# Modulated transformer block with S5 scan, Fourier mixing and routed experts

A Trainium2 kernel in raw Bass, and a series of changes to it. Each change is traced through the code, then its result is given.

The kernel runs one block over 256 tokens: an S5 state-space mixer, a Fourier mixer, and a 32-expert feed-forward network with routing, between modulated norms. Each engine has its own hand-written instruction stream, and semaphores are the only order between the streams. Most early TensorEngine results pass through jobs over five PSUM banks: `claim` waits for the bank's earlier jobs to be drained, `bank_full` announces a filled job, and `drained` frees the bank. Inside an engine, `link` raises a chain semaphore and waits for it, so that dependent instructions follow completed ones. In the expert loop six weight tiles in `ring` are refilled by DMA while the TensorEngine, ScalarE and the vector engine hand each round along through semaphores that count rounds.

## The inputs

The reference program's inputs, by name, type and shape:

~~~text
x_prompt: float32 [1, 128, 1024]
x_sample: float32 [1, 128, 1024]
c: float32 [1, 1024]
state_s5_re: float32 [1, 1, 2, 48, 64]
state_s5_im: float32 [1, 1, 2, 48, 64]
c_ctx: float32 [1024]
w_ada: float32 [1, 1024, 6144]
b_ada: float32 [1, 6144]
norm1_g: float32 [1, 1024]
w_in: float32 [1, 1024, 1024]
s5_lam_re: float32 [1, 2, 48, 64]
s5_lam_im: float32 [1, 2, 48, 64]
s5_log_dt: float32 [1, 2, 48]
s5_b_re: float32 [1, 2, 48, 64, 16]
s5_b_im: float32 [1, 2, 48, 64, 16]
s5_c_re: float32 [1, 2, 48, 16, 64]
s5_c_im: float32 [1, 2, 48, 16, 64]
s5_d: float32 [1, 768]
s5_w_glu: float32 [1, 768, 768]
w_fnet: float32 [1, 4, 64, 64]
w_out: float32 [1, 1024, 1024]
norm2_g: float32 [1, 1024]
w_router: float32 [1, 1024, 32]
b_router: float32 [1, 32]
w_gate: float32 [1, 32, 1024, 1024]
b_gate: float32 [1, 32, 1024]
w_up: float32 [1, 32, 1024, 1024]
b_up: float32 [1, 32, 1024]
w_down: float32 [1, 32, 1024, 1024]
b_down: float32 [1, 32, 1024]
norm_f_g: float32 [1024]
~~~

## The kernel

This version passes the check below. Parts that the changes do not touch are left out, as marked.

~~~python
import math
from contextlib import ExitStack
import numpy as np
import concourse.bass as bass
from concourse import mybir
F32 = mybir.dt.float32
BF16 = mybir.dt.bfloat16
I32 = mybir.dt.int32
ALU = mybir.AluOpType
ACT = mybir.ActivationFunctionType
AX = mybir.AxisListType
P = 128
D = 1024
L = 128
KD = D // P
CH = 4
NC = L // CH
G = 48
NP = G // 2
HS = 16
ST = 64
DS5 = G * HS
NCT = DS5 // P
TC = 2 * NC
NE = 32
SL_ = 64
NR = NE + 4 * 2 * L // SL_
NRT = NR + 1
HALF = 512
MODW = 256
EPS = 1e-6
TWO_PI = 2.0 * math.pi
C1 = 6.28125
C2 = float(np.float32(np.round((TWO_PI - C1) * 2.0 ** 20) / 2.0 ** 20))
C3 = TWO_PI - C1 - C2
ROUND_MAGIC = 1.5 * 2.0 ** 23
_C = {}
_w = 0
for _n, _k in (("ident", P), ("ones", P), ("ssel", P), ("triu", P), ("cosL", P), ("sinL", P),
               ("ccbd", P), ("nscbd", P), ("wfbd", 2 * P), ("iota", 256), ("eye", NE)):
    _C[_n] = (_w, _w + _k)
    _w += _k
CW = _w
def constant_tile():
    t = np.zeros((P, CW), np.float32)
    def put(name, a):
        t[:a.shape[0], _C[name][0]:_C[name][0] + a.shape[1]] = a
# ... lines 48 to 65 left out
    put("iota", np.tile(np.arange(256.0), (P, 1)))
    put("eye", np.tile(np.eye(NE), (4, 1)))
    return t
def position_table():
    t = np.arange(L)
    q = D // 4
    omega = (np.float32(1.0) / np.float32(10000.0) ** (np.arange(q, dtype=np.float32) / np.float32(q))).astype(np.float32)
    def emb(p):
        a = p.astype(np.float32)[:, None] * omega[None]
        return np.concatenate([np.sin(a), np.cos(a)], -1)
    return np.concatenate([emb(t // 64), emb(t % 64)], -1).astype(np.float32)
def build(nc, cst_d, pos_d, x_prompt, x_sample, c_lat, st_re, st_im, c_ctx, w_ada, b_ada, norm1_g, w_in,
          lam_re, lam_im, log_dt, b_re, b_im, c_re, c_im, d_skip, w_glu, w_fnet, w_out, norm2_g,
# ... lines 79 to 81 left out
    with ctx:
        BASE = 16512
        SLOT = 4 * D * 4
        RING = BASE
        E_OFF = RING + 3 * SLOT
        W_OFF = RING + 6 * SLOT
        R_OFF = W_OFF + 8 * D * 4
        top = [0]
        def at(name, off, shape, dt=F32):
            n = int(np.prod(shape[1:])) * (2 if dt == BF16 else 4)
            top[0] = max(top[0], off + n)
            return nc.alloc_sbuf_tensor_at(name, shape, dt, offset=off)
        ring = [at(f"ring{i}", RING + i * SLOT, [P, 4, D]) for i in range(6)]
        natB = at("natB", RING, [96, 2 * ST, HS])
        natC = at("natC", RING + 8192, [96, HS, 2, ST])
        ca = at("ca", E_OFF, [P, 2, 2, 5, HS, NP])
        U = at("U", E_OFF + 30720, [P, G, TC])
        DU = at("DU", E_OFF + 30720 + 12288, [P, NP, TC])
        gm = [at(f"gm{d}", E_OFF + 30720 + d * 12288, [P, 2, CH, HS, NP]) for d in range(2)]
        Bt = at("Bt", W_OFF + 6144, [P, HS, 96])
        Ct = at("Ct", W_OFF + 12288, [P, HS, 96])
        h_tok = at("h_tok", W_OFF + 18432, [P, 2, D])
        bbx = [at(f"bbx{d}", (W_OFF + 26624, E_OFF + 30720)[d], [P, NP, 2, 2, HS]) for d in range(2)]
        uc = at("uc", W_OFF, [64, G, 2, CH, HS])
        SL = at("SL", W_OFF, [P, 2, 2, NC + 1, G])
        ufT = at("ufT", W_OFF + 26624, [P, 2, 2, L])
        Zs = at("Zs", W_OFF + 28672, [P, 2, 2, 256])
        wout = at("wout", W_OFF, [P, KD, D])
        GT = at("GT", R_OFF, [P, G, P])
        Zg = at("Zg", R_OFF, [P, NP, TC])
# ... lines 112 to 114 left out
        h2 = at("h2", R_OFF, [P, 2, D])
        bdn = at("bdn", R_OFF + 8192, [NE, D])
        braw = at("braw", R_OFF + 12288, [96, 2, D])
        MISC = R_OFF + 20480
        T_OFF = R_OFF + 24576
        T = at("T", T_OFF, [P, NP, CH * HS])
        bias3 = at("bias3", T_OFF, [96, 2, D], BF16)
        wrt = at("wrt", T_OFF + 4096, [P, KD, NE])
        G_OFF = T_OFF + 6144
        tmpg = at("tmpg", G_OFF, [P, CH, HS, NP])
        KK = at("KK", G_OFF, [P, 6, 7 * HS])
        tmpc = at("tmpc", G_OFF + 6144, [P, 5, HS, NP])
        SM = G_OFF + 6144 + 7680
        wglu = at("wglu", G_OFF, [P, NCT, DS5])
        X_OFF = G_OFF + 18432
        x_tok = at("x_tok", X_OFF, [P, 2, D])
        mod = at("mod", X_OFF + 8192, [P, 6 * MODW])
        HT_OFF = X_OFF + 8192 + 6144
        hT = at("hT", HT_OFF, [P, KD, 256])
        ycT = at("ycT", HT_OFF, [P, KD, 256])
        CO = HT_OFF + 8192
# ... lines 136 to 152 left out
        def C(name, rows=slice(None)):
            a, b = _C[name]
            return cst[rows, a:b]
        PT = at("PT", SM, [P, 288])
# ... lines 157 to 168 left out
        XT = at("XT", G_OFF + 2048, [P, 4, P])
# ... lines 170 to 194 left out
        ps = ctx.enter_context(nc.psum_tensor("ps", [P, 8, HALF], F32))
        kd_dram = nc.dram_tensor("k_windows", [G * HS, 7 * HS], F32, kind="Internal").ap()
        S = {}
        def sem(name):
            if name not in S:
                S[name] = ctx.enter_context(nc.semaphore(name))
            return S[name]
        NB = 5
        STAGES = (("params", 1), ("B", 4), ("Cc", 4), ("gt0", 6), ("gt1", 6), ("m12", 1),
# ... lines 204 to 213 left out
        def bank(stage, i=0):
            return ps[:, (first[stage] + i) % NB, :]
        def claim(pe, stage, i=0):
            n = first[stage] + i
            if n >= NB:
                pe.wait_ge(bank_drained[n % NB], n // NB)
            return ps[:, n % NB, :]
        def filled(eng, stage, i=0):
            eng.wait_ge(bank_full, first[stage] + i + 1)
            return ps[:, (first[stage] + i) % NB, :]
        def drained(ins, stage, i=0):
            ins.then_inc(bank_drained[(first[stage] + i) % NB], 1)
        OUT = [[ps[:, 2 * tau + dh, :] for dh in range(2)] for tau in range(2)]
# ... lines 227 to 231 left out
        early_used = [sem(f"early_used{i}") for i in range(3)]
        def early_wait(eng, unit):
            n = early_id[unit]
            eng.wait_ge(early_in[n % 3], 16 * (n // 3 + (1 if n % 3 else 2)))
            return ring[n % 3]
        def early_release(ins, unit):
            ins.then_inc(early_used[early_id[unit] % 3], 1)
        block = ctx.enter_context(nc.Block())
        def tok_rows(j, s):
            b = (j % 2) * 64 + s * 32
            return slice(b, b + 32), j // 2
        W6 = [(w_gate, 0), (w_gate, 1), (w_up, 0), (w_up, 1), (w_down, 0), (w_down, 1)]
        UNITS = ("g0", "g1", "u0", "u1", "d0", "d1")
        unit_in = [sem(f"expert_{u}_in") for u in UNITS]
        unit_used = [sem(f"expert_{u}_used") for u in UNITS]
        def halves(w, e, b):
            return w[0, e].rearrange("(b k p) c -> b p k c", b=2, p=P)[b]
        @block.sync
        def _(sp):
            def load(dst, src, s):
                sp.dma_start(dst, src).then_inc(sem(s), 16)
# ... lines 253 to 264 left out
            for half, t in ((0, c_re), (1, c_im)):
                for g2 in range(2):
                    sp.dma_start(natC[half * G:(half + 1) * G, :, g2, :],
                                 t.rearrange("a d (k g) h p -> g (a d k) h p", g=2)[g2]).then_inc(sem("natC_in"), 16)
            for j in range(CH):
                for s, t in ((0, x_prompt), (1, x_sample)):
# ... lines 271 to 296 left out
            for i in range(3):
                last = max(n for n in early_id.values() if n % 3 == i)
                sp.wait_ge(early_used[i], last // 3 + 1)
                sp.dma_start(ring[i][:, :, :], halves(W6[i][0], 0, W6[i][1])).then_inc(unit_in[i], 16)
            sp.wait_ge(sem("s5_read"), 1)
            sp.wait_ge(sem("du_dead"), 6)
            load(wout[:, :, :], w_out[0].rearrange("(k p) c -> p k c", p=P), "wout_in")
            for i in range(3, 6):
                sp.dma_start(ring[i][:, :, :], halves(W6[i][0], 0, W6[i][1])).then_inc(unit_in[i], 16)
            load(wrt[:, :, :], w_router[0].rearrange("(k p) e -> p k e", p=P), "route_in")
            sp.wait_ge(sem("x2_ready"), 4)
            sp.wait_ge(sem("ss_ready"), 4)
            load(brt[:, :], b_router, "route_in")
            load(bdn[:, :], b_down[0], "route_in")
            for n in range(3):
                for i, t in ((0, b_gate), (1, b_up)):
# ... lines 313 to 317 left out
            with sp.Fori(1, NE) as e:
                done = sp.value_load(tbl[0:1, bass.ds(e + (2 * NRT + 1), 1)], min_val=1, max_val=NR)
                for i in range(6):
                    sp.wait_ge(unit_used[i], done)
                    w = W6[i][0][0].rearrange("e (b k p) c -> e b p k c", b=2, p=P)
                    sp.dma_start(ring[i][:, :, :],
                                 w[bass.ds(e, 1), W6[i][1]].rearrange("e p k c -> (e p) k c")).then_inc(unit_in[i], 16)
            sp.wait_ge(sem("y_ready"), 2)
# ... lines 326 to 331 left out
        def scan(eng, link, d):
            tp, tq = scan_p[:, d], scan_q[:, d]
            ar = a4r[:, d * NP:(d + 1) * NP].unsqueeze(2).broadcast_to([P, NP, 2])
            ar2 = ar.unsqueeze(1).broadcast_to([P, 2, NP, 2])
            ai2 = a4i[:, :, d * NP:(d + 1) * NP].unsqueeze(3).broadcast_to([P, 2, NP, 2])
            v = lambda a: a.rearrange("p r (k s) -> p r k s", s=2)
            for step in range(NC):
                prev, cur = (step, step + 1) if d == 0 else (NC - step, NC - 1 - step)
                xp, xc = SL[:, :, d, prev, :], SL[:, :, d, cur, :]
                xs = SL[:, ::-1, d, prev, :]
                link(eng.tensor_tensor(v(tp), ar2, v(xp), ALU.mult))
                link(eng.tensor_tensor(v(tq), ai2, v(xs), ALU.mult))
                link(eng.tensor_tensor(tp, tp, tq, ALU.add))
                link(eng.tensor_tensor(xc, xc, tp, ALU.add))
        def loc_out(copy, b, kb, r):
            for d in range(2):
                o = SL[:, r, d, 1 - d:1 - d + NC, 8 * kb:8 * kb + 8].rearrange("p c x -> p x c")
                ins = copy(o, b[:, d * 256:(d + 1) * 256].rearrange("p (x c) -> p x c", c=NC))
            return ins
        def twice(b):
            return b.rearrange("p (g h) -> p g h", h=HS).unsqueeze(2).broadcast_to([64, 24, 2, HS])
        def zc_view(i):
            return zc[:, :, P * i:P * (i + 1)].rearrange("p j (g h) -> p g j h", h=HS)
        @block.gpsimd
        def _(pool):
            n = [0]
            def link(ins):
                n[0] += 1
                ins.then_inc(sem("pool_chain"), 1)
                pool.wait_ge(sem("pool_chain"), n[0])
            pool.memset(mod[:, :], 0.0).then_inc(sem("cleared"), 1)
            pool.memset(gains[:, :, :], 0.0).then_inc(sem("cleared"), 1)
            pool.memset(bbx[0][:, :, :, :, :], 0.0).then_inc(sem("cleared"), 1)
            pool.memset(cs[:, :], 0.0).then_inc(sem("cleared"), 1)
            pool.wait_ge(sem("small_in"), 16 * 8)
            pool.tensor_copy(natT[:, :, :], rawT[:, :].unsqueeze(2).broadcast_to([G, 2, ST])).then_inc(sem("nat_rep"), 1)
            pool.tensor_copy(natD[:, :, :, :], rawD[:, :, :].unsqueeze(2).broadcast_to([NP, 2, CH, HS]))\
                .then_inc(sem("nat_rep"), 1)
            pool.wait_ge(sem("nat_rep"), 2)
            pool.wait_ge(sem("x_in"), 16 * 8)
            pool.wait_ge(sem("pos_in"), 16 * 4)
            for j in range(CH):
                rows, tau = tok_rows(j, 1)
                pool.tensor_tensor(x_tok[rows, tau, :], x_tok[rows, tau, :], h_tok[rows, tau, :], ALU.add)\
                    .then_inc(sem("pos_added"), 1)
                pool.wait_ge(sem("pos_added"), j + 1)
            pool.wait_ge(sem("powers"), 2)
            pool.wait_ge(sem("Ct_ready"), 4)
            for d in range(2):
                step = slice(None) if d == 0 else slice(None, None, -1)
                ar, ai = (Ap[:, r, step, d * NP:(d + 1) * NP].unsqueeze(2).broadcast_to([P, 5, HS, NP]) for r in range(2))
                cr, ci = (Ct[:, :, r * G + d * NP:r * G + (d + 1) * NP].unsqueeze(1).broadcast_to([P, 5, HS, NP])
                          for r in range(2))
                re, im = ca[:, d, 0], ca[:, d, 1]
                link(pool.tensor_tensor(re, cr, ar, ALU.mult))
                link(pool.tensor_tensor(tmpc[:, :, :, :], ci, ai, ALU.mult))
                link(pool.tensor_tensor(re, re, tmpc[:, :, :, :], ALU.subtract))
                link(pool.tensor_tensor(im, cr, ai, ALU.mult))
                link(pool.tensor_tensor(tmpc[:, :, :, :], ci, ar, ALU.mult))
                link(pool.tensor_tensor(tmpc[:, :, :, :], im, tmpc[:, :, :, :], ALU.add))
                link(pool.tensor_scalar(im, tmpc[:, :, :, :], -1.0, None, ALU.mult))
                pool.sem_inc(sem("ca_ready"), 1)
            pool.wait_ge(sem("windows"), 2)
            pool.dma_start(kd_dram.rearrange("(b r) c -> r b c", r=P), KK[:, :, :]).then_inc(sem("kd_out"), 16)
            pool.wait_ge(sem("kd_out"), 16)
            win = kd_dram.rearrange("(k g h) c -> g h k c", g=2, h=HS)
            for g2 in range(2):
                for j in range(CH):
                    r0 = 64 * g2 + 16 * j
                    pool.dma_start(T[r0:r0 + 16, :, :], win[g2, :, :, (3 - j) * HS:(7 - j) * HS])\
                        .then_inc(sem("T_in"), 16)
            pool.wait_ge(sem("U_ready"), 6)
            for g2 in range(2):
                rows = slice(64 * g2, 64 * g2 + 64)
                pool.tensor_tensor(DU[rows, :, :], U[rows, g2::2, :],
                                   dcol[rows, :].unsqueeze(2).broadcast_to([64, NP, TC]), ALU.mult)\
                    .then_inc(sem("du_ready"), 1)
                pool.wait_ge(sem("du_ready"), g2 + 1)
            pool.wait_ge(sem("loc_ready_act"), 6)
            pool.wait_ge(sem("loc_ready_dve"), 6)
            pool.wait_ge(sem("init_ready"), 1)
            scan(pool, link, 1)
            pool.sem_inc(sem("scan_pool"), 1)
            pool.wait_ge(sem("braw_in"), 16 * 6)
            pool.wait_ge(sem("y_filled"), 1)
            pool.wait_ge(sem("glu_filled"), 1)
            link(pool.tensor_copy(bias3[:, :, :], braw[:, :, :]))
# ... lines 419 to 424 left out
        def _(pe):
            ident = C("ident")
            def tr(out, src, last=None):
                k = src.shape[0]
                return pe.transpose(out, src, ident[0:k, 0:k])
            def full(ins):
                ins.then_inc(bank_full, 1)
            pe.wait_ge(sem("cst_in"), 16)
            pe.wait_ge(sem("small_in"), 16 * 8)
            pe.wait_ge(sem("nat_rep"), 2)
            b = claim(pe, "params")
            tr(b[:, 0:96], natL[:, :])
# ... lines 437 to 468 left out
            def gt_tables(d):
                pe.wait_ge(sem("gm_ready"), d + 1)
                g = gm[d][:, :, :, :, :].rearrange("p r j h k -> p (r j h) k")
                for i in range(6):
                    b = claim(pe, f"gt{d}", i)
                    for n in range(4):
                        ins = tr(b[:, n * P:(n + 1) * P], g[:, :, 4 * i + n])
                    full(ins)
            def spread(stage, rows):
                for q in range(4):
                    b = claim(pe, stage, q)
                    full(pe.matmul(b[:, 0:MODW], C("ssel", slice(32 * q, 32 * q + 32)), rows[32 * q:32 * q + 32, :],
                                   start=True, stop=True))
# ... lines 482 to 495 left out
            def turn_tokens(stage, src, ready):
                pe.wait_ge(sem(ready), 8)
                for i in range(4):
                    b = claim(pe, stage, i)
                    for k in range(2):
                        for tau in range(2):
                            ins = tr(b[:, k * 256 + tau * P:k * 256 + (tau + 1) * P],
                                     src[:, tau, (2 * i + k) * P:(2 * i + k + 1) * P])
                    full(ins)
# ... lines 505 to 653 left out
            for tau in range(2):
                o = b[:, tau * NE:(tau + 1) * NE]
                pe.matmul(o, C("ones", slice(0, 1)), brt[:, :], start=True, stop=False)
                for k in range(KD):
                    ins = pe.matmul(o, hT[:, k, tau * P:(tau + 1) * P], wrt[:, k, :], start=False, stop=(k == KD - 1))
            full(ins)
            pe.wait_ge(sem("mask_ready"), 1)
            b = claim(pe, "rk")
            pe.matmul(b[:, 0:NE], C("triu"), gt[:, 0, :], start=True, stop=True)
            pe.matmul(b[:, NE:2 * NE], C("ones"), gt[:, 0, :], start=True, stop=False)
            pe.matmul(b[:, NE:2 * NE], C("triu"), gt[:, 1, :], start=False, stop=True)
            for tau in range(2):
                ins = pe.matmul(b[0:NE, 64:65], gt[:, tau, :], C("ones")[:, 0:1], start=(tau == 0), stop=(tau == 1))
            full(ins)
            pe.wait_ge(sem("rounds_ready"), 1)
            b = claim(pe, "cu")
            full(pe.matmul(b[0:NE, 0:1], C("triu", slice(0, NE))[:, 0:NE], cnt[:, 1:2], start=True, stop=True))
            pe.wait_ge(sem("cmp_ready"), 1)
            b = claim(pe, "tb")
            pe.matmul(b[0:1, 0:NRT], C("ones", slice(0, NE))[:, 0:1], cmp[:, 0:NRT], start=True, stop=True)
            pe.matmul(b[0:1, NRT:2 * NRT], cnt[:, 1:2], cmp[:, 0:NRT], start=True, stop=True)
            pe.matmul(b[0:1, 2 * NRT:2 * NRT + 1], cnt[:, 1:2], C("ones", slice(0, NE))[:, 0:1], start=True, stop=True)
            full(pe.matmul(b[0:1, 2 * NRT + 1:2 * NRT + 1 + NE], cnt[:, 1:2], C("triu", slice(0, NE))[:, 0:NE],
                           start=True, stop=True))
            pe.wait_ge(sem("comb_ready"), 1)
            b = claim(pe, "cb")
            for tau in range(2):
                ins = tr(b[0:NE, tau * P:(tau + 1) * P], comb[:, tau, :])
            full(ins)
            pe.wait_ge(sem("combT_ready"), 1)
            for bb in range(NB):
                pe.wait_ge(bank_drained[bb], len([n for n in range(njobs) if n % NB == bb]))
            for tau in range(2):
                for dh in range(2):
                    pe.matmul(OUT[tau][dh], combT[:, tau * P:(tau + 1) * P], bdn[:, dh * HALF:(dh + 1) * HALF],
                              start=True, stop=False, skip_group_check=True)
            pe.wait_ge(sem("tables"), 1)
            total = pe.value_load(tbl[0:1, 2 * NRT:2 * NRT + 1], min_val=NE, max_val=NR)
            def gather(r):
                pe.wait_ge(sem("sel_ready"), r + 1)
                for tau in range(2):
                    for dh in range(2):
                        ins = pe.matmul(pX[64 * dh:64 * dh + 64, :], sel[:, tau, :],
                                        h2[:, tau, dh * HALF:(dh + 1) * HALF], start=(tau == 0), stop=(tau == 1),
                                        skip_group_check=True)
                ins.then_inc(sem("gathered"), 1)
                pe.wait_ge(sem("Xs_ready"), r + 1)
                for n in range(4):
                    ins = tr(pT[:, n * P:(n + 1) * P], Xs[:, n * P:(n + 1) * P])
                ins.then_inc(sem("X_turned"), 1)
            def turn_sel(r):
                pe.wait_ge(sem("sel_ready"), r + 1)
                for tau in range(2):
                    ins = tr(pX[:, tau * P:(tau + 1) * P], selw[:, tau, :, :].rearrange("p a b -> p (a b)"))
                ins.then_inc(sem("sel_turned"), 1)
            gather(0)
            turn_sel(0)
            pe.wait_ge(sem("bias_ready"), 1)
            with pe.Fori(0, total) as R:
                e = pe.value_load(tbl[0:1, bass.ds(R, 1)], min_val=0, max_val=NE - 1)
                pe.wait_ge(sem("XT_ready"), R + 1)
                pe.wait_ge(sem("selb_ready"), R + 1)
                for m, out in ((0, pG), (1, pU)):
                    for fh in range(2):
                        pe.matmul(out[64 * fh:64 * fh + 64, :], selb[:, :], bias3[:, m, fh * HALF:(fh + 1) * HALF],
                                  start=True, stop=False, skip_group_check=True)
                    for k in range(KD):
                        i = 2 * m + k // 4
                        if k % 4 == 0:
                            pe.wait_ge(unit_in[i], 16 * e + 16)
                        for fh in range(2):
                            ins = pe.matmul(out[64 * fh:64 * fh + 64, :], XT[:, k % 4, (k // 4) * 64:(k // 4) * 64 + 64],
                                            ring[i][:, k % 4, fh * HALF:(fh + 1) * HALF], start=False,
                                            stop=(k == KD - 1), skip_group_check=True)
                        if k % 4 == 3:
                            ins.then_inc(unit_used[i], 1)
# ... lines 730 to 733 left out
                for n in range(4):
                    ins = tr(pT[:, n * P:(n + 1) * P], acts[:, n * P:(n + 1) * P])
                ins.then_inc(sem("act_turned"), 1)
                pe.wait_ge(sem("actT_ready"), R + 1)
                for k in range(KD):
                    i = 4 + k // 4
# ... lines 740 to 748 left out
                for tau in range(2):
                    for dh in range(2):
                        rows = slice(64 * dh, 64 * dh + 64)
                        ins = pe.matmul(OUT[tau][dh], selT[rows, tau * P:(tau + 1) * P], ys[rows, :],
                                        start=False, stop=False, skip_group_check=True)
                ins.then_inc(sem("scattered"), 1)
                turn_sel(R + 1)
            pe.wait_ge(sem("gainf_in"), 32)
            pe.wait_ge(sem("selT_ready"), total + 1)
            pe.wait_ge(sem("XT_ready"), total + 1)
            for q in range(4):
                rows = slice(32 * q, 32 * q + 32)
                pe.matmul(ps[:, 4 + q, 0:MODW], C("ssel", rows), mod[rows, 5 * MODW:6 * MODW], start=True, stop=True)
                ins = pe.matmul(ps[:, 4 + q, MODW:2 * MODW], C("ssel", rows), gains[rows, 0, :], start=True, stop=True)
            ins.then_inc(sem("end_rows"), 1)
        @block.scalar
        def _(act):
# ... lines 766 to 773 left out
                b = filled(act, "Cc", i)
                ins = act.copy(Ct[:, 4 * i:4 * i + 4, :], b[:, 0:384].rearrange("p (h x) -> p h x", x=96))
                drained(ins, "Cc", i)
            act.wait_ge(bank_drained[(first["Cc"] + 3) % NB], (first["Cc"] + 3) // NB + 1)
            act.sem_inc(sem("Ct_ready"), 4)
            act.wait_ge(sem("pos_added"), 4)
            for tau in range(2):
                act.activation(h_tok[:, tau, :], x_tok[:, tau, :], ACT.Square, accum_out=ss[:, tau:tau + 1])\
                    .then_inc(sem("ss_ready"), 1)
            for d in range(2):
                if d == 1:
                    act.wait_ge(sem("ms_ready"), 1)
                    act.activation(ss[:, 4:6], ss[:, 2:4], ACT.Sqrt).then_inc(sem("rms_ready"), 1)
                for i in range(6):
                    b = filled(act, f"gt{d}", i)
                    k = d * NP + 4 * i
                    drained(act.copy(GT[:, k:k + 4, :], b.rearrange("p (k x) -> p k x", x=P)), f"gt{d}", i)
            act.wait_ge(bank_drained[(first["gt1"] + 5) % NB], (first["gt1"] + 5) // NB + 1)
            act.sem_inc(sem("GT_ready"), 12)
            for i in (1, 3):
                b = filled(act, "hT", i)
                ins = act.copy(hT[:, 2 * i:2 * i + 2, :], b.rearrange("p (k x) -> p k x", x=256))
# ... lines 796 to 798 left out
            def copy_signal(dst, src, stage, i, s):
                drained(act.copy(dst, src), stage, i)
                n = first[stage] + i
                act.wait_ge(bank_drained[n % NB], n // NB + 1)
                act.sem_inc(sem(s), 1)
# ... lines 804 to 859 left out
            for tau in range(2):
# ... lines 861 to 863 left out
                act.wait_ge(sem("ss_ready"), 3 + tau)
            act.wait_ge(sem("ms_ready"), 2)
            act.activation(ss[:, 4:6], ss[:, 2:4], ACT.Sqrt).then_inc(sem("rms_ready"), 1)
            for i in (1, 3):
                b = filled(act, "h2T", i)
# ... lines 869 to 873 left out
            def empty_x(r):
                act.wait_ge(sem("gathered"), r + 1)
                act.copy(Xs[:, :], pX).then_inc(sem("Xs_ready"), 1)
            def empty_sel(r):
                act.wait_ge(sem("sel_turned"), r + 1)
                act.copy(selT[:, :], pX[:, 0:2 * P]).then_inc(sem("selT_ready"), 1)
            act.wait_ge(sem("bias_ready"), 1)
# ... lines 881 to 892 left out
            for tau in range(2):
# ... lines 894 to 896 left out
                act.wait_ge(sem("ss_ready"), 5 + tau)
            act.wait_ge(sem("ms_ready"), 3)
            act.activation(ss[:, 4:6], ss[:, 2:4], ACT.Sqrt).then_inc(sem("rms_ready"), 1)
            act.wait_ge(sem("state_out"), 32)
        @block.vector
        def _(dve):
            n_ = [0]
            def link(ins):
                n_[0] += 1
                ins.then_inc(sem("dve_chain"), 1)
                dve.wait_ge(sem("dve_chain"), n_[0])
            def tt(o, a, b_, op):
                link(dve.tensor_tensor(o, a, b_, op))
            def copy_signal(dst, src, stage, i, s):
                drained(dve.tensor_copy(dst, src), stage, i)
                n = first[stage] + i
                dve.wait_ge(bank_drained[n % NB], n // NB + 1)
                dve.sem_inc(sem(s), 1)
# ... lines 915 to 945 left out
            A = lambda r, m: Ap[:, r, m, :]
            tt(A(0, 1), v(4), v(9), ALU.mult)
            tt(A(1, 1), v(4), v(8), ALU.mult)
            def cmul(ore, oim, ar, ai, br, bi, t):
                tt(ore, ar, br, ALU.mult)
                tt(t, ai, bi, ALU.mult)
                tt(ore, ore, t, ALU.subtract)
                tt(oim, ar, bi, ALU.mult)
                tt(t, ai, br, ALU.mult)
                tt(oim, oim, t, ALU.add)
# ... lines 956 to 980 left out
            def bbx_fill(d):
                j0 = CH - 1 if d == 0 else 0
                if d == 0:
                    dve.wait_ge(sem("cleared"), 4)
                else:
                    dve.wait_ge(bank_full, first["gt0"] + 6)
                    link(dve.memset(bbx[1][:, :, :, :, :], 0.0))
                for g2 in range(2):
                    rows = slice(64 * g2, 64 * g2 + 64)
                    for r in range(2):
                        link(dve.tensor_copy(bbx[d][rows, :, r, g2, :].rearrange("p k h -> p h k"), gm[d][rows, r, j0, :, :]))
                dve.sem_inc(sem("bbx_ready"), 1)
            for d in range(2):
# ... lines 994 to 998 left out
                dve.sem_inc(sem("gm_ready"), 1)
                bbx_fill(d)
            def norm_scale(nth):
                dve.wait_ge(sem("ss_ready"), 2 * nth)
                link(dve.tensor_scalar(ss[:, 2:4], ss[:, 0:2], 1.0 / D, EPS, ALU.mult, ALU.add))
                dve.sem_inc(sem("ms_ready"), 1)
                dve.wait_ge(sem("rms_ready"), nth)
                link(dve.reciprocal(ss[:, 6:8], ss[:, 4:6]))
            def mod_rows(j, gain=None):
                dve.wait_ge(sem("mod_filled"), 2 * (j // 2) + 2)
                m = mod[:, j * MODW:(j + 1) * MODW]
                tt(m, ps[:, 5 + j // 2, (j % 2) * MODW:(j % 2 + 1) * MODW], m, ALU.add)
                if gain is not None:
                    link(dve.scalar_tensor_tensor(out=m, in0=m, scalar=1.0, in1=gains[:, gain, :], op0=ALU.add, op1=ALU.mult))
                dve.sem_inc(sem("mod_rows"), 1)
            def modulate(dst, s_gs, s_sh, ready):
                for q in range(4):
                    b = filled(dve, s_gs, q)
                    for tau in range(2):
                        ins = dve.scalar_tensor_tensor(out=dst[:, tau, q * MODW:(q + 1) * MODW],
                                                       in0=x_tok[:, tau, q * MODW:(q + 1) * MODW],
                                                       scalar=ss[:, 6 + tau:7 + tau], in1=b[:, 0:MODW],
                                                       op0=ALU.mult, op1=ALU.mult)
                    drained(ins, s_gs, q)
# ... lines 1023 to 1087 left out
            dve.sem_inc(sem("fs_ready"), 1)
            dve.wait_ge(sem("du_ready"), 2)
            for kb in range(3):
                for g2 in range(2):
# ... lines 1092 to 1174 left out
            tt(brt_f[:, 0:NRT], C("iota", slice(0, 1))[:, 0:NRT], b[0:1, NRT:2 * NRT], ALU.subtract)
            link(dve.tensor_scalar(tbl[:, NRT:2 * NRT], brt_f[:, 0:NRT], float(SL_), None, ALU.mult))
            link(dve.tensor_copy(tbl[:, 2 * NRT:2 * NRT + 1 + NE], b[0:1, 2 * NRT:2 * NRT + 1 + NE]))
            dve.sem_inc(bank_drained[first["tb"] % NB], 1)
            dve.sem_inc(sem("tables"), 1)
            b = filled(dve, "cb")
            link(dve.tensor_copy(combT[:, :], b[0:NE, 0:256]))
            dve.sem_inc(bank_drained[first["cb"] % NB], 1)
            dve.sem_inc(sem("combT_ready"), 1)
            total = dve.value_load(tbl[0:1, 2 * NRT:2 * NRT + 1], min_val=NE, max_val=NR)
            def select(r):
                e = dve.value_load(tbl[0:1, bass.ds(r, 1)], min_val=0, max_val=NE - 1)
                base = dve.value_load(tbl[0:1, bass.ds(r + NRT, 1)], min_val=0, max_val=256 - SL_)
                lo = _C["iota"][0]
                slots = cst[:, bass.ds(base + lo, SL_)]
                for tau in range(2):
                    dve.tensor_scalar(sel[:, tau, :], slots, rank[:, tau, bass.ds(e, 1)], None, ALU.is_equal)
                    for n in range(2):
                        ins = dve.tensor_scalar(selw[:, tau, n, :], slots, rank[:, tau, bass.ds(e, 1)],
                                                comb[:, tau, bass.ds(e, 1)], ALU.is_equal, ALU.mult)
                ins.then_inc(sem("sel_ready"), 1)
                return e
            def bias_row(e):
                dve.tensor_copy(selb[:, :], cst[0:96, bass.ds(e + _C["eye"][0], 1)].broadcast_to([96, SL_]))\
                    .then_inc(sem("selb_ready"), 1)
            dve.wait_ge(sem("bias_ready"), 1)
            bias_row(select(0))
            dve.wait_ge(sem("X_turned"), 1)
            dve.tensor_copy(XT[:, :, :], pT.rearrange("p (n x) -> p n x", x=P)).then_inc(sem("XT_ready"), 1)
            with dve.Fori(0, total) as R:
                dve.wait_ge(sem("gathered"), R + 1)
                dve.wait_ge(sem("sel_turned"), R + 1)
                e1 = select(R + 1)
                dve.wait_ge(unit_used[1], R + 1)
                dve.tensor_scalar(gcl[:, :], pG, 7.0, None, ALU.min).then_inc(sem("gcl_ready"), 1)
                dve.wait_ge(unit_used[3], R + 1)
                dve.tensor_scalar(upc[:, :], pU, 7.0, -7.0, ALU.min, ALU.max).then_inc(sem("upc_ready"), 1)
                bias_row(e1)
                dve.wait_ge(sem("upc_ready"), R + 1)
                dve.wait_ge(sem("gcl_ready"), R + 1)
                dve.scalar_tensor_tensor(out=upc[:, :], in0=upc[:, :], scalar=1.0, in1=gcl[:, :], op0=ALU.add,
                                         op1=ALU.mult).then_inc(sem("glin_ready"), 1)
                dve.wait_ge(sem("glin_ready"), R + 1)
                dve.wait_ge(sem("sgm_ready"), R + 1)
                dve.tensor_tensor(acts[:, :], upc[:, :], sgm[:, :], ALU.mult).then_inc(sem("act_ready"), 1)
                dve.wait_ge(sem("X_turned"), R + 2)
                dve.tensor_copy(XT[:, :, :], pT.rearrange("p (n x) -> p n x", x=P)).then_inc(sem("XT_ready"), 1)
                dve.wait_ge(sem("act_turned"), R + 1)
                dve.tensor_copy(actT[:, :, :], pT.rearrange("p (n x) -> p n x", x=P)).then_inc(sem("actT_ready"), 1)
            dve.wait_ge(sem("scattered"), total)
            dve.wait_ge(sem("gathered"), total + 1)
            dve.wait_ge(sem("g2_ready"), 4)
            for tau in range(2):
                for dh in range(2):
                    tt(Xs[:, :], OUT[tau][dh], g2s[:, dh * HALF:(dh + 1) * HALF], ALU.mult)
                    x = x_tok[:, tau, dh * HALF:(dh + 1) * HALF]
                    tt(x, x, Xs[:, :], ALU.add)
                    dve.sem_inc(sem("x3_ready"), 1)
            norm_scale(3)
            for tau in range(2):
                for q in range(4):
                    link(dve.scalar_tensor_tensor(out=h2[:, tau, q * MODW:(q + 1) * MODW],
                                                  in0=x_tok[:, tau, q * MODW:(q + 1) * MODW],
                                                  scalar=ss[:, 6 + tau:7 + tau], in1=ps[:, 4 + q, MODW:2 * MODW],
                                                  op0=ALU.mult, op1=ALU.mult))
                dve.sem_inc(sem("y_ready"), 1)
_INS = ['x_prompt', 'x_sample', 'c', 'state_s5_re', 'state_s5_im', 'c_ctx', 'w_ada', 'b_ada', 'norm1_g', 'w_in',
# ... lines 1242 to 1244 left out
_OUTS = [(1, L, D), (1, L, D), (1, 1, 2, G, ST), (1, 1, 2, G, ST)]
def kernel(**inputs):
    import concourse.bacc as bacc
    from concourse.bass_utils import run_bass_kernel_spmd
    nc = bacc.Bacc("TRN2", target_bir_lowering=False, num_devices=1)
    arrays, args = {}, []
    for name, a in [("constants", constant_tile()), ("positions", position_table())] + \
# ... lines 1252 to 1254 left out
        args.append(nc.dram_tensor(f"in_{name}", a.shape, mybir.dt.from_np(a.dtype), kind="ExternalInput").ap())
    for i, shape in enumerate(_OUTS):
        args.append(nc.dram_tensor(f"out_{i}", shape, F32, kind="ExternalOutput").ap())
    build(nc, *args)
    r = run_bass_kernel_spmd(nc, [arrays], core_ids=[0])
    return tuple(r.results[0][f"out_{i}"] for i in range(len(_OUTS)))
~~~

## The check

Each version is built for the chip and then run in the instruction-level simulator with its race detector on. The run must end, and the outputs must be finite and agree with the reference within bounds. A version can fail by a data race (a PSUM bank conflict among them), a semaphore race, a deadlock, NaN or inf, wrong values, a read of memory that it has not written, or a refusal by the build. The simulator fills memory that was never written with NaN and refuses most reads of bytes that still belong to an earlier tile.

## Change 1, to the kernel above

~~~diff
--- before.py
+++ after.py
@@ -339,7 +339,7 @@
                 prev, cur = (step, step + 1) if d == 0 else (NC - step, NC - 1 - step)
                 xp, xc = SL[:, :, d, prev, :], SL[:, :, d, cur, :]
                 xs = SL[:, ::-1, d, prev, :]
-                link(eng.tensor_tensor(v(tp), ar2, v(xp), ALU.mult))
+                eng.tensor_tensor(v(tp), ar2, v(xp), ALU.mult)
                 link(eng.tensor_tensor(v(tq), ai2, v(xs), ALU.mult))
                 link(eng.tensor_tensor(tp, tp, tq, ALU.add))
                 link(eng.tensor_tensor(xc, xc, tp, ALU.add))
~~~

In `scan`, the first multiply of each step, which writes `tp`, is issued without `link`, so it neither raises the chain semaphore nor is followed by its own wait. Two things are to be checked: whether the wait behind the `tq` multiply also guarantees that `tp` is complete when the add reads it, and whether the previous step's last read of `tp` is finished before this multiply overwrites it.

`tp` and `tq` are slices of two tiles, `scan_p` and `scan_q`. In `scan(pool, link, 1)` both multiplies cover 128 partitions from partition 0, so each Q7 core has the same sixteen partitions in both. The Trainium skill (GPSIMD Engine Reference) states that a core starts the next instruction once its share of the last is done, and that completion means all eight cores are done with their writes landed. The completion of the `tq` multiply therefore stands behind every core's share of `tp`. `n[0]` counts linked instructions only, so increments and waits both drop to three per step. Where `eng` is the vector engine, its queue is first-in first-out, and the whole `tq` multiply with its wait lies between the write of `tp` and the read.

The last read of `tp` is `link(eng.tensor_tensor(xc, xc, tp, ALU.add))`. Its wait precedes the next step's multiply, so that read is finished and the new `xp`, which is this `xc`, is complete. Before step 0, the `du_ready` waits have cleared the earlier Pool multiplies.

Verdict: it passes the check.

Result: the version passed the check.

## Change 2, to the kernel above

~~~diff
--- before.py
+++ after.py
@@ -383,10 +383,10 @@
                 cr, ci = (Ct[:, :, r * G + d * NP:r * G + (d + 1) * NP].unsqueeze(1).broadcast_to([P, 5, HS, NP])
                           for r in range(2))
                 re, im = ca[:, d, 0], ca[:, d, 1]
-                link(pool.tensor_tensor(re, cr, ar, ALU.mult))
+                pool.tensor_tensor(re, cr, ar, ALU.mult)
                 link(pool.tensor_tensor(tmpc[:, :, :, :], ci, ai, ALU.mult))
                 link(pool.tensor_tensor(re, re, tmpc[:, :, :, :], ALU.subtract))
-                link(pool.tensor_tensor(im, cr, ai, ALU.mult))
+                pool.tensor_tensor(im, cr, ai, ALU.mult)
                 link(pool.tensor_tensor(tmpc[:, :, :, :], ci, ar, ALU.mult))
                 link(pool.tensor_tensor(tmpc[:, :, :, :], im, tmpc[:, :, :, :], ALU.add))
                 link(pool.tensor_scalar(im, tmpc[:, :, :, :], -1.0, None, ALU.mult))
~~~

In the GpSimd loop that builds `ca`, the first multiplies into `re` and into `im` are issued without `link`, so no wait follows either one directly. Two things are to be checked: whether `re` is complete when the subtract reads it behind the link on the `tmpc` multiply, and whether `im` is complete when the add into `tmpc` reads it behind the next link.

For each `d`, `re` is `ca[:, d, 0]`, written by the unlinked multiply; the linked multiply into `tmpc` comes next, then the subtract that reads both. `ca` takes 30720 bytes at `E_OFF` and `tmpc` 7680 bytes at `G_OFF + 6144`. Every operand covers 128 partitions from partition 0, so core k has the same sixteen partitions throughout. A core works in strict order and starts its share of the `tmpc` multiply after its share of `re`. The link waits until all eight cores have completed the second, so `re` is complete at the subtract. `n[0]` rises only in `link`, so increments and waits are both five per `d`.

The multiply into `im`, `ca[:, d, 1]`, starts behind the subtract's link, which has also ended the last read of the old `tmpc`. The linked multiply that refills `tmpc` follows on the same cores, and its completion covers each core's share of `im`. The add then finds both operands written. The links on the add and on the `tensor_scalar` clear the chain before `ca_ready` and the next `d`.

Verdict: it passes the check.

Result: the version passed the check.

## Change 3, to the kernel above

~~~diff
--- before.py
+++ after.py
@@ -406,7 +406,6 @@
                 pool.tensor_tensor(DU[rows, :, :], U[rows, g2::2, :],
                                    dcol[rows, :].unsqueeze(2).broadcast_to([64, NP, TC]), ALU.mult)\
                     .then_inc(sem("du_ready"), 1)
-                pool.wait_ge(sem("du_ready"), g2 + 1)
             pool.wait_ge(sem("loc_ready_act"), 6)
             pool.wait_ge(sem("loc_ready_dve"), 6)
             pool.wait_ge(sem("init_ready"), 1)
~~~

GpSimd no longer waits on `du_ready` after each of the two multiplies that fill the partition halves of `DU`. Two things are to be checked: whether the two multiplies, and the GpSimd instructions that follow, touch no bytes that need the removed order, and whether the vector engine's wait for `du_ready` at 2 still means that both halves of `DU` have landed.

The multiply for `g2 = 0` covers partitions 0 to 63 and the one for `g2 = 1` partitions 64 to 127; their halves of `DU` and `U` are disjoint. GpSimd deals partitions to cores in sixteens from an instruction's first partition, so both use cores 0 to 3, and core 0 takes 64 to 79 of the second. The next Pool instruction is the first multiply of `scan(pool, link, 1)` over 128 partitions, where core 4 takes 64 to 79.

Core 4 has no share in the second multiply. The Trainium skill (GPSIMD Engine Reference) states that a core moves on once its own share is done, and that consecutive Pool instructions are no barrier. The waits between, `loc_ready_act`, `loc_ready_dve` and `init_ready`, announce the contents of `SL`; the multiplies raise only `du_ready`. Core 4 can thus read partitions 64 to 79 while core 0 still reads them.

Each multiply raises `du_ready` once, on completion, so the vector engine's wait at 2 still means that both halves have landed. `DU` is whole, but the reads by cores 0 and 4 form a data race.

Verdict: it fails with a data race.

Result: the version failed with a data race.

~~~text
RaceCondition: Serialization hazard (Pool instruction with Q7 core 0 reading SBUF partitions 64-79 then Pool instruction with Q7 core 4 reading SBUF partitions 64-79): the earlier instruction is Pool instruction #40 and engine Pool is only synchronized with Pool instructions through #29 when the current instruction issues; two Q7 cores both reading, or both writing, the same 16 SBUF partitions at the same time can corrupt data and hang the Pool engine (seen on trn2 hardware). Make the Pool engine wait for the earlier instruction's completion before it issues the current one.
Earlier instruction:
I-371 :  PL TensorTensor out=[dt.float32@DU_59_set+98304:[[1536, 64], [1, 1536]]] in=[dt.float32@U_58_set+196672:[[3072, 64], [128, 24], [1, 64]], dt.float32@dcol_96_set+1536:[[24, 64], [1, 24], [0, 64]]] op=AluOpType.mult  update:S[du_ready]++1
[cut]
~~~
